# A change to a kernel

A Trainium2 kernel in Tile. Each change is traced through the code before it is run; then its result is given, and at the end why.

## The inputs

From the reference program:

~~~python
D_MODEL = 1024
BATCH = 1
SEQ = 256
DEPTH = 2
GRID_W = 64
CTX_LEN = 256
D_MIX = D_MODEL
MIX_W = D_MIX // 4
EPS = 1e-6
GLA_HEADS = 4
GLA_DK = MIX_W // GLA_HEADS // 2
GLA_DV = MIX_W // GLA_HEADS
GLA_RANK = 16
GLA_GATE_NORM = 16.0
GLA_CHUNK = 16
RET_HEADS = 4
RET_DK = MIX_W // RET_HEADS
RET_DV = MIX_W // RET_HEADS
RET_CHUNK = 64
ROPE_BASE = 10000.0
S5_GROUP_CH = 16
S5_GROUPS = MIX_W // S5_GROUP_CH
S5_STATE = 64
DN_HEADS = 4
DN_DK = MIX_W // DN_HEADS
DN_DV = MIX_W // DN_HEADS
DN_CONV = 5
DN_CHUNK = 64
N_EXPERTS = 16
N_GROUPS = 4
EXPERTS_PER_GROUP = N_EXPERTS // N_GROUPS
TOP_K = 2
D_FF_EXPERT = D_MODEL // 2
N_MOD = 6
D_IN = sum(IN_SIZES)
F32 = jnp.float32
kernel_name = 'hybrid_dit_gla_ret_s5_gdn_moe'
~~~

The reference program's inputs, by name, type and shape:

~~~text
x: float32 [1, 256, 1024]
c: float32 [1, 1024]
ctx: float32 [1, 256, 1024]
c_ctx: float32 [1024]
w_ada: float32 [2, 1024, 6144]
b_ada: float32 [2, 6144]
norm_g: float32 [2, 2, 1024]
w_in: float32 [2, 1024, 3120]
w_out: float32 [2, 1024, 1024]
gla_gk_w: float32 [2, 2, 16, 128]
gla_gk_b: float32 [2, 2, 128]
ret_decay_logit: float32 [2, 2, 4]
s5_lambda_re: float32 [2, 2, 16, 64]
s5_lambda_im: float32 [2, 2, 16, 64]
s5_log_dt: float32 [2, 2, 16]
s5_b_re: float32 [2, 16, 64, 16]
s5_b_im: float32 [2, 16, 64, 16]
s5_c_re: float32 [2, 16, 16, 64]
s5_c_im: float32 [2, 16, 16, 64]
s5_d: float32 [2, 256]
s5_glu_w: float32 [2, 256, 256]
s5_glu_b: float32 [2, 256]
dn_conv_w: float32 [2, 5, 768]
dn_a_log: float32 [2, 2, 4]
dn_dt_bias: float32 [2, 2, 4]
router_w: float32 [1024, 16]
router_b: float32 [16]
moe_w_gate: float32 [2, 16, 1024, 512]
moe_w_up: float32 [2, 16, 1024, 512]
moe_w_down: float32 [2, 16, 512, 1024]
final_norm_g: float32 [1024]
~~~

## The kernel

This version passes the check below. Parts that the changes do not touch are left out, as marked.

~~~python
import numpy as np
import concourse.bass as bass
import concourse.tile as tile
from concourse import mybir
F32 = mybir.dt.float32
F32R = mybir.dt.float32r
BF16 = mybir.dt.bfloat16
I32 = mybir.dt.int32
AF = mybir.ActivationFunctionType
ALU = mybir.AluOpType
AX = mybir.AxisListType
PSUM = bass.MemoryType.PSUM
D = 1024
T = 512
LC = 256
EPS = 1e-6
FLOOR = -43.0
def shape_consts():
    c = {}
    p = np.arange(128)
    u, r = p[:, None], p[None, :]
    c["ident"] = (u == r).astype(np.float32)
# ... lines 23 to 67 left out
EARLY = ("ident", "eps", "ones", "pick")
class Consts:
    def __init__(self, nc, pool, src):
        self.nc, self.src, self.at = nc, src, {}
        blocks = self.blocks()
        widths = [sum(v.shape[1] for n, v in blocks.items() if (n in EARLY) == e) for e in (True, False)]
        self.t = [pool.tile([128, w], F32, name=f"consts{i}") for i, w in enumerate(widths)]
        at = [0, 0]
        for n, v in blocks.items():
            i = int(n not in EARLY)
            self.at[n] = (i, at[i], at[i] + v.shape[1])
            at[i] += v.shape[1]
    @staticmethod
    def blocks():
        b = shape_consts()
        return {n: b[n] for n in sorted(b, key=lambda n: n not in EARLY)}
    def load(self, i):
        a = self.t[0].shape[1]
        self.nc.sync.dma_start(self.t[i], self.src[:, a:] if i else self.src[:, :a])
    def __getitem__(self, k):
        i, a, b = self.at[k]
        return self.t[i][:, a:b]
    @staticmethod
    def array():
        return np.ascontiguousarray(np.concatenate(list(Consts.blocks().values()), axis=1).astype(np.float32))
class K:
    def __init__(self, tc, C, ps, u, sm, ring):
        self.tc, self.nc, self.C, self.ps, self.up, self.sm, self.rp = tc, tc.nc, C, ps, u, sm, ring
        self.eps = C["eps"]
        self.track = "a"
        self.cls, self.at, self.phase = 0, {}, 0
    def bank(self, name, track=None):
        t = track or self.track
        return self.ps.tile([128, 512], F32, name="ps_" + name, tag=t, bufs=BANKS[t])
    def u(self, name, n=1024, track=None):
        t = track or self.track
        return self.up.tile([128, 1024], F32, name=name, tag=t, bufs=TILES[t])[:, :n]
    def order(self, i):
        t = self.tc
        self.at[self.cls] = t.cur_priority
        self.cls = i = i + self.phase
        t.cur_priority = self.at.setdefault(i, int(100000 * i))
    def ring(self, name="ring", which=0):
        return self.rp.tile([128, 2048], F32, name=name, tag=f"ring{which}", bufs=RINGS[which])
    def parts(self, src, name, track="w"):
        n = int(np.prod(src.shape[1:]))
        out = []
        for x in ("hi", "lo"):
            t = self.u(f"{name}_{x}", n, track).bitcast(F32R)[:src.shape[0]]
            if len(src.shape) == 3:
                t = t.rearrange("p (a n) -> p a n", a=src.shape[1])
            out.append(t)
        self.nc.scalar.activation(out[0], src, AF.Copy)
        self.nc.vector.tensor_tensor(out[1], src, out[0].bitcast(F32), ALU.subtract)
        return out
    def exp_ln(self):
        self.tc.keep_in_program_order(self.nc.scalar.preload_act_table_set("natural_log_exp_and_others"))
    def s(self, name, shape, bufs=1):
        return self.sm.tile(shape, F32, name=name, tag=name, bufs=bufs)
def sigmoid(nc, t):
    nc.scalar.activation(t, t, AF.Ln, bias=1.0)
    nc.scalar.activation(t, t, AF.Exp, scale=-1.0)
def gla(k, qT, kT, v, zT, gkw, t0):
    nc, C = k.nc, k.C
    nt = 4 - t0
    q0 = t0 * 128
    NQ = nt * 128
    la = k.u("gla_la").rearrange("p (t n) -> p t n", t=4)
    for half in range(2):
        lo = k.bank("gla")
# ... lines 138 to 164 left out
    S = [{}, {}]
# ... lines 166 to 183 left out
    A = []
# ... lines 185 to 187 left out
    AD = k.u("gla_AD", 4 * nt * 32).rearrange("p (h t r) -> p h t r", h=4, t=nt)
    def level(lv, track=None):
# ... lines 190 to 220 left out
        xs = [level(lv) if lv > 1 else (qT, kT[:, q0:]) for lv in lvs]
# ... lines 222 to 289 left out
def ret(k, qT, kT, v, dlog, t0):
    nc, C = k.nc, k.C
    nt = 4 - t0
    NQ = nt * 128
# ... lines 294 to 319 left out
        pv = p.rearrange("p (a n) -> p a n", a=2)
        xs = x[:, :, o:o + 256]
# ... lines 322 to 327 left out
    for half in range(2):
# ... lines 329 to 335 left out
    S = [{}, {}]
# ... lines 337 to 357 left out
    A = []
# ... lines 359 to 396 left out
def tri_inverse(nc, N, G, X, P):
    def view(t, row, col, n, nr, ncol, step):
        return bass.AP(tensor=t.tensor, offset=t.offset + col * 32 + row,
                       ap=[list(t.ap[0]), [step, n], [32, ncol], [1, nr]])
    nc.vector.tensor_scalar(view(G, 1, 0, 16, 1, 1, 66), view(N, 1, 0, 16, 1, 1, 66), -1.0, None, op0=ALU.mult)
    for b in (2, 4, 8):
        nb = 16 // b
        step = 2 * b * 33
        C, A = view(N, b, 0, nb, b, b, step), view(G, 0, 0, nb, b, b, step)
        B, O = view(G, b, b, nb, b, b, step), view(G, b, 0, nb, b, b, step)
# ... lines 407 to 416 left out
    def dot(eng, out, left, right, nr, ncol, nk, scratch):
        pv = scratch[:, :ncol * nr * nk].rearrange("p (c r k) -> p c r k", c=ncol, r=nr)
        eng.tensor_tensor(pv, left.rearrange("p k r -> p r k")[:, None].to_broadcast([128, ncol, nr, nk]),
                          right[:, :, None].to_broadcast([128, ncol, nr, nk]), ALU.mult)
        if eng is nc.vector:
            eng.tensor_reduce(out, pv, op=ALU.add, axis=AX.X)
        else:
            while nk > 2:
                nk //= 2
                eng.tensor_tensor(pv[:, :, :, :nk], pv[:, :, :, :nk], pv[:, :, :, nk:2 * nk], ALU.add)
            eng.tensor_tensor(out, pv[:, :, :, 0], pv[:, :, :, 1], ALU.add)
# ... lines 428 to 434 left out
def dn(k, dram, xs, cw, gab, prm, t0):
    nc, C = k.nc, k.C
    nt = 4 - t0
    NQ = nt * 128
# ... lines 439 to 474 left out
    def in_rows(y):
        r = k.u("dn_rows")
        for half in range(2):
            p = k.bank("dn")
            for t in range(2):
                for hp in range(2):
                    tt = 2 * half + t
                    o = (2 * t + hp) * 128
                    nc.tensor.transpose(p[:, o:o + 128], y[:, hp, tt * 128:(tt + 1) * 128], C["ident"])
            nc.scalar.activation(r[:, half * 512:half * 512 + 512], p, AF.Copy)
        return r.rearrange("p (t h n) -> p t h n", t=4, h=4)
# ... lines 486 to 509 left out
    pv = p[:, :128].rearrange("p (a t n) -> p a t n", a=4, t=4)
# ... lines 511 to 519 left out
    nb, later, first = t1[:, :, :8], t1[:, :, 8:12], t1[:, :, 12:]
# ... lines 521 to 535 left out
    be = k.s("dn_be", [128, 4, 8])
# ... lines 537 to 550 left out
        pv = p.rearrange("p (q r) -> p q r", q=16)
# ... lines 552 to 579 left out
    ktb, xl = xx[:, :512], xx[:, 512:].rearrange("p (t h r) -> p t h r", t=4, h=4)
# ... lines 581 to 602 left out
        k.track = "a"
    k.order(k.tune["inv"])
    N, G = k.u("dn_N"), k.u("dn_G")
# ... lines 606 to 608 left out
    X = k.u("dn_X")
    X, gb = X[:, :512], X[:, 512:]
    P = [p[:, i:i + 1024] for p in (k.ring("dn_P", 1), k.ring("dn_P", 1)) for i in (0, 1024)]
# ... lines 612 to 621 left out
        k.track = "a"
# ... lines 623 to 643 left out
    xl = xl.rearrange("p t h r -> p (t h) r")
    xe, gq = (x.rearrange("p (q r) -> p q r", q=16) for x in (xx[:, :512], gb))
# ... lines 646 to 651 left out
    pv, xv = (x.rearrange("p (t h) r -> p t h r", t=4) for x in (p, xe))
# ... lines 653 to 669 left out
    for d in range(2):
        f = slice(4 * d, 4 * d + 4)
        VB = vr if d else k.u("dn_VB").rearrange("p (t h n) -> p t h n", t=4, h=4)
        KO.append(kr if d else KO0)
        for out, src, fac, eng in ((KE, kr, eg[:, 0], nc.vector), (VB, vr, be, nc.gpsimd), (KO[d], kr, eg[:, 1], nc.gpsimd)):
# ... lines 675 to 685 left out
        for half in range(2):
# ... lines 687 to 754 left out
    for n in range(8):
        for d in range(2):
# ... lines 757 to 759 left out
            S = sbd[d][n % 2]
# ... lines 761 to 803 left out
def cmul(nc, eng, o, a, b, tmp, neg_im=False):
    eng.tensor_tensor(o[0], a[0], b[0], ALU.mult)
    eng.tensor_tensor(tmp, a[1], b[1], ALU.mult)
    eng.tensor_tensor(o[0], o[0], tmp, ALU.subtract)
    eng.tensor_tensor(o[1], a[0], b[1], ALU.mult)
    eng.tensor_tensor(tmp, a[1], b[0], ALU.mult)
    if neg_im:
        nc.vector.scalar_tensor_tensor(o[1], o[1], -1.0, tmp, op0=ALU.mult, op1=ALU.subtract)
    else:
        eng.tensor_tensor(o[1], o[1], tmp, ALU.add)
def s5_steps(k, lam):
# ... lines 815 to 817 left out
    def w(i):
        return sm[:, i]
    TWO_PI = 6.283185307179586
# ... lines 821 to 858 left out
    for _ in range(3):
# ... lines 860 to 867 left out
def s5(k, dram, dramk, st, get, bc, dskip, gw, gb, t0):
# ... lines 869 to 874 left out
    k.track = "b"
# ... lines 876 to 882 left out
        hi = [pw[:, i, n:n + 1].to_broadcast([128, n, 16]) for i in range(2)]
# ... lines 884 to 887 left out
        pv = pw[:, i].rearrange("p n g -> p g n")
# ... lines 889 to 899 left out
    def spread(eng, name, h, src, a0, pp, neg):
        gs = slice(8 * h, 8 * h + 8)
        o = [k.u(name).rearrange("p (g t c) -> p g t c", g=8, t=8) for _ in range(2)]
        tm = k.u("s5_tm").rearrange("p (g t c) -> p g t c", g=8, t=8)
        cmul(nc, eng, o, [src[:, a0 + i, gs, None].to_broadcast([128, 8, 8, 16]) for i in range(2)],
             [pp[:, i, gs, :, None].to_broadcast([128, 8, 8, 16]) for i in range(2)], tm, neg_im=neg)
        return o
    def matrices(h):
        F = spread(e, "s5_F", h, bbv, 0, pin, False)
# ... lines 909 to 918 left out
        E = spread(v, "s5_E", h, bcv, 2, pout, True)
# ... lines 920 to 945 left out
    W = [k.u("s5_W").rearrange("p (g n) -> p g n", g=16) for _ in range(2)]
    R = k.u("s5_R")
# ... lines 948 to 954 left out
    for n in (1, 2, 4, 8, 16, 32):
        m = min(n, 63 - n)
        cmul(nc, e, [W[i][:, :, n + 1:n + 1 + m] for i in range(2)], [W[i][:, :, 1:m + 1] for i in range(2)],
             [W[i][:, :, n:n + 1].to_broadcast([128, 16, m]) for i in range(2)], tw[:, :, :m])
    yield
    k.track = "b"
# ... lines 961 to 969 left out
    for h in range(2):
        inj, E, Tm = M0 if h == 0 else matrices(1)
        hs = slice(8 * h, 8 * h + 8)
        I = k.u("s5_I").rearrange("p (a g n) -> p a g n", a=2, g=8)
# ... lines 974 to 987 left out
        v.tensor_tensor(I[:, 0], I[:, 0], t[:, 0], ALU.add)
        v.tensor_tensor(I[:, 1], I[:, 1], t[:, 1], ALU.subtract)
        for i in range(2):
            v.tensor_tensor_scan(t[:, i].rearrange("p g n -> p (g n)"), R[:, 512 * h:512 * h + 512],
# ... lines 992 to 995 left out
        e.tensor_tensor(t[:, 1], w[0], t[:, 1], ALU.mult)
        for i, op in ((0, ALU.subtract), (1, ALU.add)):
            v.tensor_tensor(w[i][f, :, 1:], t[f, i, :, :63], I[f, i, :, :63], op)
            x, y1, z1 = (a.rearrange("p g (e n) -> p g e n", e=2) for a in (w[i][b], t[b, i], I[b, i]))
# ... lines 1000 to 1006 left out
        pv = p[:, :8 * nch].rearrange("p (g n) -> p g n", g=8)
# ... lines 1008 to 1025 left out
    k.track = "b"
# ... lines 1027 to 1040 left out
        v.tensor_scalar(x, p[:, :n], gb[:, o:o + 1], FLOOR, op0=ALU.add, op1=ALU.max)
        nc.scalar.activation(x, x, AF.Exp, scale=-1.0)
        sigmoid(nc, x)
        v.tensor_tensor(out[:, o].rearrange("p (n s) -> p s n", s=8), yt[:, o], x.rearrange("p (s n) -> p s n", s=8),
                        ALU.mult)
    yield out
SECTIONS = dict(gq=(0, 128), gk=(128, 256), gv=(256, 512), gg=(512, 768), gz=(768, 800), rq=(800, 1056), rk=(1056, 1312),
                rv=(1312, 1568), rg=(1568, 1824), su=(1824, 2080), dq=(2080, 2336), dk=(2336, 2592), dv=(2592, 2848),
                dg=(2848, 3104), ab=(3104, 3120))
LOADS = (("dk",), ("gz", "ab"), ("dv",), ("dq",), ("gv",), ("gq", "gk"), ("su",), ("rk",), ("rq",), ("rv",), ("gg",), ("dg",),
         ("rg",))
BIG, CAP_BIG, CAP = 6, 128, 64
PARTS = ((3, 6, 3), (8, 0, 0))
VIA = 15
ROWS = CAP * VIA + (CAP_BIG - CAP) * BIG
GROUPS = [(0,)] + [(BIG + 2 * i, i + 1, BIG + 2 * i + 1) for i in range(BIG - 1)]
KEPT = ("gz", "gv", "gqk", "rk", "rv", "rq", "gg", "dg", "rg")
def width(load):
    return sum(SECTIONS[n][1] - SECTIONS[n][0] for n in load)
def small_params(a):
    def per_part(x):
        x = np.asarray(x)
        return np.moveaxis(x.reshape(-1, 128), 1, 0)
    def everywhere(x):
        x = np.asarray(x).reshape(1, -1)
        return np.broadcast_to(x, (128, x.size))
# ... lines 1067 to 1077 left out
    lam = [np.asarray(a[n]).transpose(1, 3, 0, 2) for n in ("s5_lambda_re", "s5_lambda_im")]
    lam.append(np.repeat(np.asarray(a["s5_log_dt"]).transpose(1, 0, 2)[:, None], 64, 1))
    blocks["lam"] = np.stack(lam, 2).reshape(128, 96)
    for i in range(2):
# ... lines 1082 to 1098 left out
def arrays(a):
# ... lines 1100 to 1105 left out
    w = a["w_in"].reshape(2, 8, 128, 3120)
    for j, load in enumerate(LOADS):
        cols = np.concatenate([w[..., SECTIONS[n][0]:SECTIONS[n][1]] for n in load], -1)
        out[f"w_in{j}"] = cols.transpose(0, 2, 1, 3).reshape(2, 128, -1)
# ... lines 1110 to 1112 left out
    d = a["moe_w_down"].reshape(32, 4, 128, 2, 512).transpose(0, 3, 2, 1, 4).reshape(32, 2, 128, 2048)
    out["w_moe"] = np.concatenate([g, u, d], 1)
    gk = np.zeros((2, 33, 256), np.float32)
    gk[:, :16, :128] = a["gla_gk_w"][:, 0]
# ... lines 1117 to 1120 left out
    for n in ("s5_b_re", "s5_b_im"):
        bc.append(np.tile(a[n].transpose(0, 2, 1, 3).reshape(2, 64, 256), (1, 2, 1)))
    for n in ("s5_c_re", "s5_c_im"):
        bc.append(np.tile(a[n].transpose(0, 3, 1, 2).reshape(2, 64, 256), (1, 2, 1)))
# ... lines 1125 to 1127 left out
def mods(k, P, sc, w, mod, layer, part):
# ... lines 1129 to 1139 left out
    nc.vector.tensor_tensor(mod[:, 4 * part:4 * part + 4], q[:, :8].rearrange("p (a b) -> p a b", b=2),
                            P["b_ada"][:, o:o + 4][:, :, None].to_broadcast([128, 4, 2]), ALU.add)
def rstd(k, xT, lo, hi):
    nc, C = k.nc, k.C
    n = hi - lo
    p = k.bank("rstd")
    for r in range(4):
        sq = k.u("sq", 2 * n).rearrange("p (a n) -> p a n", a=2)
        nc.scalar.activation(sq, xT.t[r].rearrange("p (a n) -> p a n", a=2)[:, :, lo:hi], AF.Square)
        for e in range(2):
            j = 2 * (r % 2) + e
# ... lines 1151 to 1160 left out
    def __init__(self, k, name, n, track="w", dt=F32):
        self.n, self.per = n, 1024 // n
        self.t = [k.u(name, track=track).bitcast(dt) for _ in range(8 // self.per)]
    def __call__(self, i, a=0, b=None):
        o = (i % self.per) * self.n
        return self.t[i // self.per][:, o + a:o + (self.n if b is None else b)]
def modulate(k, xT, g, mod, shift, lo, parts):
    nc = k.nc
    n = T - lo
    A = k.s("mod_A", [128, 8, 2], bufs=2)
# ... lines 1171 to 1191 left out
def product3(nc, p, x, w, i, n, step=512):
    m = p.shape[-1]
    for a, b in ((0, 0), (0, 1), (1, 0)):
        for o in range(0, m, step):
            c = slice(o, min(o + step, m))
            nc.tensor.matmul(p[:, c], x[a], w[b][:, c], start=i + a + b + o == 0, stop=i == n - 1 and a == 1,
                             skip_group_check=True)
def project(k, hT, w, load, t0, take, ready=()):
    nc = k.nc
    name = load[0]
    ready = list(ready)
    def parts(src):
        if ready:
            return ready.pop(0)
        k.order(k.tune["split"])
        q = k.parts(src, "wi")
        k.order(k.tune["proj"])
        return q
    def done(*a):
        k.order(k.tune["take"])
        take(*a)
        k.order(k.tune["proj"])
    if name in ("gv", "rv"):
        ws = []
# ... lines 1216 to 1243 left out
def mixers(k, I, P, S, modulated, load_w, between, layer):
    nc, C = k.nc, k.C
    t0 = 2 * layer
    NQ = T - t0 * 128
# ... lines 1248 to 1283 left out
    def proj(name, w=None, ready=()):
        j = [name in load for load in LOADS].index(True)
        project(k, hT, load_w(j) if w is None else w, LOADS[j], t0, take, ready)
    def kept(name, n=1024):
        t = k.u("k_" + name, n)
        nc.sync.dma_start(t, keep[name][:, :n])
        return t
    def two(t):
        return t.rearrange("p (a n) -> p a n", a=2)
    def four(t):
        return t.rearrange("p (t n) -> p t n", t=4)
    def s5_in():
        return got["su"].rearrange("p (h s n) -> p h s n", h=2, s=8)
    def glu_w():
        gw = k.u("glu_w", 512)
        nc.sync.dma_start(gw, I["glu_w"][layer])
        return gw.rearrange("p (h n) -> p h n", h=2)
# ... lines 1301 to 1306 left out
    k.track = "b"
# ... lines 1308 to 1323 left out
        k.track = "a"
        next(m_dn)
        k.track = "b"
# ... lines 1327 to 1340 left out
    k.track = "a"
# ... lines 1342 to 1347 left out
    k.track = "b"
# ... lines 1349 to 1356 left out
    k.track = "a"
    o_dn = norm_gate(k, o_d, two(kept("dg", 2 * NQ)))
    k.order(u["gla"])
    k.track = "b"
    o_gla = norm_gate(k, o, two(kept("gg", 2 * NQ)))
    k.order(u["ret"])
    k.track = "a"
# ... lines 1364 to 1366 left out
    return [o_gla, o_ret, o_s5, o_dn]
def out_project(k, ws, mix, xT, mod, t0):
    nc = k.nc
    q0 = t0 * 128
# ... lines 1371 to 1390 left out
def route(k, h2, P, nt, by_load):
# ... lines 1392 to 1394 left out
    x, sel, ms, oh1, oh2, rank, t = (buf[:, i * 64:i * 64 + nt * 16].rearrange("p (t e) -> p t e", t=nt)
                                     for i in range(7))
# ... lines 1397 to 1400 left out
    pv = p[:, :nt * 16].rearrange("p (t e) -> p t e", t=nt)
# ... lines 1402 to 1410 left out
    v.tensor_scalar(x, pv, FLOOR, None, op0=ALU.max)
# ... lines 1412 to 1423 left out
    def first_max(o, src, w):
        n = src.shape[-1]
        mb = m[:, :, None].to_broadcast([128, nt, n])
        v.tensor_reduce(m, src, op=ALU.max, axis=AX.X)
        v.tensor_tensor(o, src, mb, ALU.is_equal)
        v.tensor_tensor(o, o, w[:, None].to_broadcast([128, nt, n]), ALU.mult)
        v.tensor_reduce(m, o, op=ALU.max, axis=AX.X)
        v.tensor_tensor(o, o, mb, ALU.is_equal)
# ... lines 1432 to 1439 left out
    pv = k.bank("route")[:, :(nt + 1) * 16].rearrange("p (t e) -> p t e", e=16)
# ... lines 1441 to 1446 left out
    mxi = k.sm.tile([128, 1], I32, name="rt_mxi", tag="rt_mxi")
# ... lines 1448 to 1463 left out
    big = k.u("rt_big").rearrange("p (t a e) -> p t a e", t=4, a=16)
    sq = big[:, 0]
    l = k.u("rt_l")
    key, place, base, slots, last = (l[:, i * 16:i * 16 + 16] for i in range(5))
# ... lines 1468 to 1475 left out
    order = k.sm.tile([128, 16], I32, name="rt_order", tag="rt_order")
# ... lines 1477 to 1479 left out
    v.tensor_reduce(rby, big, op=ALU.add, axis=AX.X)
    v.tensor_scalar(base, place, float(BIG), float(CAP_BIG - CAP), op0=ALU.min, op1=ALU.mult)
    v.scalar_tensor_tensor(base, place, float(CAP), base, op0=ALU.mult, op1=ALU.add)
    v.tensor_scalar(slots, place, float(BIG), float(CAP_BIG - CAP), op0=ALU.is_lt, op1=ALU.mult)
    v.tensor_scalar(slots, slots, float(CAP), None, op0=ALU.add)
    v.tensor_tensor(key, cnt, slots, ALU.subtract)
    v.tensor_reduce(mx, key, op=ALU.max, axis=AX.X)
    v.tensor_scalar(mx, mx, 0.0, None, op0=ALU.max)
# ... lines 1488 to 1490 left out
    v.tensor_tensor(t, cw, ok, ALU.mult)
    v.tensor_tensor(cwo, cw, t, ALU.subtract)
    v.scalar_tensor_tensor(rank, pv[:, :nt], -1.0, base[:, None].to_broadcast([128, nt, 16]), op0=ALU.add, op1=ALU.add)
    v.tensor_scalar(rank, rank, float(ROWS - 1), None, op0=ALU.min)
    v.tensor_scalar(last, place, float(VIA), None, op0=ALU.is_lt)
    v.tensor_tensor(ok, ok, last[:, None].to_broadcast([128, nt, 16]), ALU.mult)
# ... lines 1497 to 1500 left out
    wm = k.s("rt_wm", [128, 2, 4])[:, :, :nt]
    for i, oh in enumerate((oh1, oh2)):
        for o, src in ((r, rank), (wm, ok)):
            v.tensor_tensor(t, oh, src, ALU.mult)
            v.tensor_reduce(o[:, i], t, op=ALU.add, axis=AX.X)
    v.tensor_tensor(wm, wm, s, ALU.mult)
    slot = k.sm.tile([128, 2, 4], I32, name="rt_slot", tag="rt_slot")
    v.tensor_copy(slot[:, :, :nt], r)
    return rsel, cwo, mxi, cw, rby, order, slot, wm, wl
def token_rows(k, h2, nt):
    nc, C = k.nc, k.C
    hi, lo = [], []
    for t in range(nt):
        a, b = k.u("h2_hi", track="a"), k.u("h2_lo", track="a")
        hi.append(a.bitcast(F32R))
        lo.append(b.bitcast(F32R))
        for half in range(2):
            p = k.bank("moe", "a")
            for i in range(4):
                nc.tensor.transpose(p[:, i * 128:(i + 1) * 128], h2(4 * half + i, t * 128, (t + 1) * 128), C["ident"])
            c = slice(512 * half, 512 * half + 512)
            nc.scalar.activation(hi[t][:, c], p, AF.Copy)
            nc.vector.tensor_tensor(lo[t][:, c], p, a[:, c], ALU.subtract)
    return hi, lo
def overflow(k, I, h2, xT, mod, cwo, mxi, nt, layer):
    nc, C = k.nc, k.C
    q0 = T - nt * 128
    def add(acc, t):
        c = q0 + t * 128
        s = 1 if c < LC else 0
        for half in range(2):
            p = k.bank("moe")
            for i in range(4):
                o = 512 * half + 128 * i
                nc.tensor.transpose(p[:, i * 128:(i + 1) * 128], acc[:, o:o + 128], C["ident"])
            for i in range(4):
                m = 4 * half + i
                x = xT(m, c, c + 128)
                nc.vector.scalar_tensor_tensor(x, p[:, i * 128:(i + 1) * 128], mod[:, 40 + m, s:s + 1], x, op0=ALU.mult,
                                               op1=ALU.add)
    n = nc.values_load(mxi[:1], min_val=0, max_val=T)
    with k.tc.If(n > 0):
        NT = nt * 128
        acc = [k.u("ov_acc") for _ in range(nt)]
        wt = [k.u("ov_w", track="w") for _ in range(2)]
        for a in acc:
            nc.gpsimd.memset(a, 0.0)
        with k.tc.For_i(0, 16, 1) as e:
            def chunk(i):
                return I["w_moe"][bass.ds(e + 16 * layer, 1), i].rearrange("a p (j n) -> p (a j) n", j=4)
            act = []
            for f in range(4):
                ps = []
                for i in (0, 2):
                    w = wt[i // 2].rearrange("p (j n) -> p j n", j=8)
                    for h in range(2):
                        nc.sync.dma_start(w[:, 4 * h:4 * h + 4], chunk(i + h)[:, :, f * 128:f * 128 + 128])
                    ps.append(k.bank("moe")[:, :NT])
                    for j in range(8):
                        nc.tensor.matmul(ps[-1], w[:, j], h2(j), start=j == 0, stop=j == 7)
                if f % 2 == 0:
                    act.append(k.u("ov_act"))
                a = act[-1][:, (f % 2) * NT:(f % 2 + 1) * NT]
                nc.scalar.activation(a, ps[0], AF.Silu)
                nc.vector.tensor_tensor(a, a, ps[1], ALU.mult)
            for half in range(2):
                c = slice(512 * half, 512 * half + 512)
                for h in range(2):
                    w = wt[h].rearrange("p (j n) -> p j n", j=2)
                    nc.sync.dma_start(w, chunk(4 + half)[:, 2 * h:2 * h + 2])
                    for t in range(nt):
                        p = k.bank("moe")
                        for f in range(2):
                            o = f * NT + t * 128
                            nc.tensor.matmul(p, act[h][:, o:o + 128], w[:, f], start=f == 0, stop=f == 1)
                        nc.vector.scalar_tensor_tensor(acc[t][:, c], p, cwo[:, t, 0:1], acc[t][:, c], op0=ALU.mult,
                                                       op1=ALU.add)
            tmp = k.u("ov_tmp", 64).rearrange("p (t e) -> p t e", t=4)[:, :nt]
            nc.vector.tensor_copy(tmp[:, :, :15], cwo[:, :, 1:])
            nc.vector.tensor_copy(cwo[:, :, :15], tmp[:, :, :15])
        for t in range(nt):
            add(acc[t], t)
class Experts:
    def __init__(self, k, acts):
        self.k, self.nc, self.acts = k, k.nc, acts
    def weights(self, e, i, src):
        k, nc = self.k, self.nc
        if e % 2 == 0:
            w = k.ring("w_moe", i % 2)
            nc.sync.dma_start(w, src)
            return lambda b: w[:, 512 * b:512 * b + 512]
        ws = [k.u("w_moe", track="w") for _ in range(2)]
        for h, w in enumerate(ws):
            nc.sync.dma_start(w, src[:, 1024 * h:1024 * h + 1024])
        return lambda b: ws[b // 2][:, b % 2 * 512:b % 2 * 512 + 512]
    def gather(self, sel, n, hi, lo):
        k, nc = self.k, self.nc
        nt = len(hi)
        xs = [k.u("xe", 4 * n, track="b") for _ in range(2)]
        for m in range(0, 8, 2):
            p = k.bank("gather", self.acts[0])[:, :2 * n]
            for i in range(2):
                ms = slice((m + i) * 128, (m + i + 1) * 128)
                for j, rows in enumerate(hi + lo):
                    nc.tensor.matmul(p[:, i * n:(i + 1) * n], rows[:, ms], sel[j % nt], start=j == 0, stop=j == 2 * nt - 1)
            x = xs[m // 4][:, m % 4 * n:(m % 4 + 2) * n]
            if m % 4:
                nc.scalar.activation(x, p, AF.Copy)
            else:
                nc.vector.tensor_copy(x, p)
        return lambda i, a, b: xs[i // 4][:, i % 4 * n + a:i % 4 * n + b]
    def inward(self, x, cap, weight):
        k, nc = self.k, self.nc
        if cap == 64:
            p = k.bank("up", "p")
            out = [p[:, :256], p[:, 256:]]
        else:
            out = [k.bank("up", "p") for _ in range(2)]
        for j in range(2):
            for half in range(2):
                w = weight(2 * j + half)
                for i in range(4):
                    kw = dict(start=half + i == 0, stop=half * 4 + i == 7, skip_group_check=True)
                    if cap == 64:
                        for c in range(2):
                            nc.tensor.matmul(out[j][64 * c:64 * c + 64], x(4 * half + i),
                                             w(i)[:, 256 * c:256 * c + 256], **kw)
                    else:
                        nc.tensor.matmul(out[j], x(4 * half + i), w(i), **kw)
        return out
    def between(self, pg, pu, cap):
        k, nc, C = self.k, self.nc, self.k.C
        n = 4 * cap
        act = k.u("act", n)
        nc.scalar.activation(act, pg, AF.Silu)
        nc.vector.tensor_tensor(act, act, pu, ALU.mult)
        p = k.bank("actT", self.acts[1])
        for f in range(n // 128):
            nc.tensor.transpose(p[:, f * 128:(f + 1) * 128], act[:, f * 128:(f + 1) * 128], C["ident"])
        aT = k.u("actT", n)
        nc.scalar.activation(aT, p[:, :n], AF.Copy)
        if cap == 64:
            return [aT[:, f * 128 + 64 * c:f * 128 + 64 * c + 64] for c in range(2) for f in range(2)]
        return [aT[:, f * 128:f * 128 + 128] for f in range(4)]
    def outward(self, aT, cap, ds):
        k, nc = self.k, self.nc
        y = k.u("y", 8 * cap)
        if cap == 64:
            p = k.bank("down", self.acts[2])
            for i in range(4):
                for half in range(2):
                    nc.tensor.matmul(p[64 * half:64 * half + 64], aT[i], ds[half](i), start=i == 0, stop=i == 3)
            nc.vector.tensor_copy(y, p)
        else:
            for half in range(2):
                p = k.bank("down", self.acts[2])
                for i in range(4):
                    nc.tensor.matmul(p, aT[i], ds[half](i), start=i == 0, stop=i == 3)
                o = y[:, 512 * half:512 * half + 512]
                if half:
                    nc.vector.tensor_copy(o, p)
                else:
                    nc.scalar.activation(o, p, AF.Copy)
        return y
    def back(self, sel, w):
        k, nc, C = self.k, self.nc, self.k.C
        nt = sel.shape[1]
        s = k.u("back", nt * 128).rearrange("p (t a s) -> p t a s", t=nt, a=2)
        nc.vector.tensor_tensor(s, sel.bitcast(F32)[:, :, None].to_broadcast([128, nt, 2, 64]),
                                w[:, :, None, None].to_broadcast([128, nt, 2, 64]), ALU.mult)
        p = k.bank("back", self.acts[1])
        for t in range(nt):
            nc.tensor.transpose(p[:, t * 128:(t + 1) * 128], s[:, t].rearrange("p a s -> p (a s)"), C["ident"])
        b = k.u("backT", nt * 128)
        nc.vector.tensor_copy(b, p[:, :nt * 128])
        return b
def selection(k, sel, ranks, cap):
    s = [128] + list(sel.shape[1:])
    k.nc.vector.tensor_tensor(sel, k.C["row_f"][:, None, None, :cap].to_broadcast(s), ranks[:, :, :, None].to_broadcast(s),
                              ALU.is_equal)
def moe(k, I, P, S, h2, xT, mod, between):
    nc, C = k.nc, k.C
    nt = 4
    k.track = "b"
    rsel, cwo, mxi, cw, rby, order, slot, wm, wl = route(k, h2, P, nt, True)
    hi, lo = token_rows(k, h2, nt)
    X = Experts(k, "aba")
    def gather(group):
        n = sum(CAP_BIG if r < BIG else CAP for r in group)
        sel = k.u("sel", nt * n).bitcast(F32R).rearrange("p (t s) -> p t s", t=nt)
        at, o = {}, 0
        for r in sorted(group):
            c = CAP_BIG if r < BIG else CAP
            at[r] = (o, o + c)
            o += c
        bigs, small = [r for r in group if r < BIG], sorted(r for r in group if r >= BIG)
        for r in bigs:
            selection(k, sel[:, :, None, slice(*at[r])], (rby if r else rsel)[:, :, r:r + 1], CAP_BIG)
        if small:
            o = at[small[0]][0]
            selection(k, sel[:, :, o:].rearrange("p t (g s) -> p t g s", s=CAP), rby[:, :, small[0]:small[-1] + 1], CAP)
        x = X.gather([sel[:, t] for t in range(nt)], n, hi, lo)
        return [(r, at[r][1] - at[r][0], lambda i, a=at[r]: x(i, *a), sel[:, :, slice(*at[r])]) for r in group]
    first = [X.weights(0, i, I["w_moe"][0, i]) for i in range(6)]
    todo = gather(GROUPS[0])
    overflow(k, I, h2, xT, mod, cwo, mxi, nt, 0)
    _, at = nc.values_load_multi_w_load_instructions(order[:1, 1:], engines=(mybir.EngineType.SP,), min_val=0, max_val=15)
    turn = [r for group in GROUPS for r in group]
    def weight(r, i):
        if not r:
            return first[i]
        return X.weights(turn.index(r), i, I["w_moe"][bass.ds(at[r - 1], 1), i].rearrange("a p n -> p (a n)"))
    groups = list(GROUPS[1:])
    before = []
    pu = X.inward(todo[0][2], todo[0][1], lambda i: weight(todo[0][0], i))
    for e in range(16):
        r, cap, _, sel = todo.pop(0)
        aT = X.between(*pu, cap)
        if len(todo) < 2 and groups:
            todo += gather(groups.pop(0))
        ds = [weight(r, 4 + half) for half in range(2)]
        if todo:
            pu = X.inward(todo[0][2], todo[0][1], lambda i: weight(todo[0][0], i))
        y = X.outward(aT, cap, ds)
        if e == 15:
            back = X.back(sel, wl)
            k.exp_ln()
            k.order(7)
            between(PARTS[0][2], True)
            k.order(6)
            break
        o = CAP * r + (CAP_BIG - CAP) * min(r, BIG)
        if cap == CAP:
            for half in range(2):
                nc.scalar.dma_start(S["Y"][o:o + cap, 512 * half:512 * half + 512], y[64 * half:64 * half + 64])
        else:
            nc.scalar.dma_start(S["Y"][o:o + cap], y)
        if e == 14:
            for t in range(nt):
                ya, yb = k.u("ya", track="a"), k.u("yb", track="a")
                for i, o in ((0, ya), (1, yb)):
                    nc.gpsimd.indirect_dma_start(out=o, out_offset=None, in_=S["Y"],
                                                 in_offset=bass.IndirectOffsetOnAxis(ap=slot[:, i, t:t + 1], axis=0))
                nc.scalar.activation(ya, ya, AF.Copy, scale=wm[:, 0, t:t + 1])
                nc.vector.scalar_tensor_tensor(ya, yb, wm[:, 1, t:t + 1], ya, op0=ALU.mult, op1=ALU.add)
                before.append(ya)
    ps = [k.bank("last", "aaaabbpp"[m]) for m in range(8)]
    for m in range(4):
        for half in range(2):
            hs = slice(64 * half, 64 * half + 64)
            nc.tensor.matmul(ps[4 * half + m], y[hs, m * 128:(m + 1) * 128], back[hs], start=True, stop=False,
                             skip_group_check=True)
    for t in range(nt):
        for m, p in enumerate(ps):
            nc.tensor.matmul(p[:, t * 128:(t + 1) * 128], before[t][:, m * 128:(m + 1) * 128], C["ident"], start=False,
                             stop=True, skip_group_check=True)
    for s in (1, 0):
        a, b = (0, LC) if s else (LC, T)
        for m, p in enumerate(ps):
            x = xT(m, a, b)
            nc.vector.scalar_tensor_tensor(x, p[:, a:b], mod[:, 40 + m, s:s + 1], x, op0=ALU.mult, op1=ALU.add)
def moe_last(k, I, P, h2, xT, mod):
    nc = k.nc
    nt, NT = 2, 256
    q0 = T - NT
    k.track = "b"
    rsel, cwo, mxi, cw = route(k, h2, P, nt, False)
    hi, lo = token_rows(k, h2, nt)
    X = Experts(k, "bbb")
    def gather(e):
        sel = k.u("sel", nt * 4 * CAP).bitcast(F32R).rearrange("p (t g s) -> p t g s", t=nt, g=4)
        selection(k, sel, rsel[:, :, e:e + 4], CAP)
        x = X.gather([sel[:, t].rearrange("p g s -> p (g s)") for t in range(nt)], 4 * CAP, hi, lo)
        return [(lambda i, a=g * CAP: x(i, a, a + CAP), sel[:, :, g]) for g in range(4)]
    todo = gather(0)
    first = [[X.weights(e, i, I["w_moe"][16 + e, i]) for i in range(n)] for e, n in ((0, 6), (1, 4))]
    overflow(k, I, h2, xT, mod, cwo, mxi, nt, 1)
    ps = [k.bank("last", "a") for _ in range(4)]
    ps = [ps[m // 2][:, m % 2 * NT:(m % 2 + 1) * NT] for m in range(8)]
    def weight(e, i):
        return first[e][i] if e < 2 and i < len(first[e]) else X.weights(e, i, I["w_moe"][16 + e, i])
    pu = X.inward(todo[0][0], CAP, lambda i: weight(0, i))
    for e in range(16):
        _, sel = todo.pop(0)
        aT = X.between(*pu, CAP)
        b = X.back(sel, cw[:, :, e])
        if len(todo) == 2 and e < 12:
            todo += gather(e + 3)
        ds = [weight(e, 4 + half) for half in range(2)]
        if todo:
            pu = X.inward(todo[0][0], CAP, lambda i: weight(e + 1, i))
        y = X.outward(aT, CAP, ds)
        for m in range(4):
            for half in range(2):
                hs = slice(64 * half, 64 * half + 64)
                nc.tensor.matmul(ps[4 * half + m], y[hs, m * 128:(m + 1) * 128], b[hs], start=e + m % 2 == 0, stop=e == 15,
                                 skip_group_check=True)
    k.exp_ln()
    for m, p in enumerate(ps):
        x = xT(m, q0, T)
        nc.vector.scalar_tensor_tensor(x, p, mod[:, 40 + m, 0:1], x, op0=ALU.mult, op1=ALU.add)
def trunk(tc, I, out):
    nc = tc.nc
    from contextlib import ExitStack
    with ExitStack() as st:
        pool = lambda n, b, **kw: st.enter_context(tc.tile_pool(name=n, bufs=b, **kw))
        pp, ring, u, sm = pool("pp", 1), pool("ring", 1), pool("u", 1), pool("sm", 1)
        ps, dr = pool("ps", 1, space=PSUM), pool("dr", 1, space=bass.MemoryType.DRAM)
        nc.scalar.preload_act_table_set("natural_log_exp_and_others")
        shapes = {n: x.shape[1] for n, x in small_params(None).items()}
        P, o = {}, 0
        pt = pp.tile([128, sum(shapes.values())], F32, name="params")
# ... lines 1813 to 1816 left out
        C = Consts(nc, pp, I["consts"])
        C.load(0)
        k = K(tc, C, ps, u, sm, ring)
        def load(src, n=2048, which=0, queue=nc.sync):
            w = k.ring(which=which)
            queue.dma_start(w[:, :n], src)
            return w
        def rows(src):
            x = Rows(k, "xT", T, "b")
            for i, t in enumerate(x.t):
                nc.sync.dma_start(t, src[:, 1024 * i:1024 * i + 1024])
            return x
        xT = rows(I["xT"])
        mod = [pp.tile([128, 48, 2], F32, name=f"mod{i}") for i in range(2)]
        S = dict(dram=[dr.tile([128, 1024], F32, name=f"scratch{i}") for i in range(4)],
                 dram5=[dr.tile([16, 8, 240], F32, name=f"scratch5{i}") for i in range(2)],
                 xT=dr.tile([128, 4096], F32, name="xT_kept"),
                 keep=[{n: dr.tile([128, 1024], F32, name=f"keep_{n}{i}") for n in KEPT} for i in range(2)],
                 Y=dr.tile([ROWS, 1024], F32, name="Y"))
        S["s5"] = s5_steps(k, P["lam"].rearrange("p (a g) -> p a g", a=3))
        sc = pp.tile([128, 8, 32], F32, name="sc")
# ... lines 1838 to 1843 left out
        nc.vector.tensor_tensor(sc[:, :, :2], cv.rearrange("p (i s) -> p i s", s=2), cs.rearrange("p (i s) -> p i s", s=2),
                                ALU.mult)
        assert 4 + sum(map(sum, PARTS)) == 24
        todo = [(i, j) for i in range(2) for j in range(12)]
        def condition(first=False, both=False):
            i, j = todo.pop(0)
            src = [I["w_ada"][12 * i + j, h] for h in range(2)]
            if first and j == 3:
                w = [[k.u("w_ada", track="w") for _ in range(2)] for _ in src]
                for ts, x in zip(w, src):
                    for a, t in enumerate(ts):
                        nc.sync.dma_start(t, x[:, 1024 * a:1024 * a + 1024])
                w = [[t[:, o:o + 512] for t in ts for o in (0, 512)] for ts in w]
            else:
                w = [load(x, which=h * (first or both)) for h, x in enumerate(src)]
                w = [[t[:, 512 * i:512 * i + 512] for i in range(4)] for t in w]
            mods(k, P, sc, w, mod[i], i, j)
        for _ in range(4):
            condition(True)
        for layer in range(2):
# ... lines 1864 to 1866 left out
            def load_w(j):
                late = layer and LOADS[j][0] in ("dk", "gz", "dv", "dq")
                n = 8 * width(LOADS[j])
                return load(I[f"w_in{j}"][layer], n, queue=nc.gpsimd if late else nc.sync)[:, :n].rearrange("p (i n) -> p i n", i=8)
            def between(n, both=False):
                for _ in range(n):
                    condition(both=both)
            def modulated():
                k.track = "a"
                return modulate(k, xT, g[:, layer, 0], mod[layer], 0, 0, True)
            if layer:
                for i, t in enumerate(xT.t):
                    nc.sync.dma_start(S["xT"][:, 1024 * i:1024 * i + 1024], t)
            mix = mixers(k, I, P, S, modulated, load_w, between, layer)
            ws = [load(I["w_out"][4 * layer + i], which=i % 2).rearrange("p (i n) -> p i n", i=8) for i in range(4)]
            xT = rows(S["xT"] if layer else I["xT"])
            out_project(k, ws, mix, xT, mod[layer], t0)
# ... lines 1884 to 1892 left out
        k.track = "b"
# ... lines 1894 to 1900 left out
TUNE = (
# ... lines 1902 to 1906 left out
TILES = dict(a=9, b=12, w=12)
BANKS = dict(a=4, b=2, p=2)
RINGS = (3, 3)
def build(nc, shapes):
    I = {n: nc.dram_tensor("in_" + n, list(s), F32, kind="ExternalInput").ap() for n, s in shapes.items()}
    out = nc.dram_tensor("out", [128, 2048], F32, kind="ExternalOutput").ap()
    with tile.TileContext(nc, schedule_with_timeline_sim=True) as tc:
        trunk(tc, I, out)
def kernel(**inputs):
    import concourse.bacc as bacc
    from concourse.bass_utils import run_bass_kernel_spmd
    arr = arrays(inputs)
    nc = bacc.Bacc("TRN2", target_bir_lowering=False, num_devices=1)
    build(nc, {n: x.shape for n, x in arr.items()})
    r = run_bass_kernel_spmd(nc, [{"in_" + n: x for n, x in arr.items()}], core_ids=[0])
    o = r.results[0]["out"]
    return np.ascontiguousarray(o.reshape(128, 8, 256).transpose(2, 1, 0).reshape(1, 256, 1024))
~~~

## The check

Each version is built for the chip and then run in the instruction-level simulator with its race detector on. The run must end, and the outputs must be finite and agree with the reference within bounds. A version can fail by a data race, a semaphore race, a deadlock, NaN or inf, wrong values, a read of memory that it has not written, or a refusal by the build. The simulator fills memory that was never written with NaN and refuses most reads of bytes that still belong to an earlier tile. Tile gives a tile its slot at its first write; tiles of one tag take their slots in the order in which the code first writes them, while other ready work may be reordered; a deadlock over slots is found when the kernel is built.

## Change 1, to the kernel above

~~~diff
--- before.py
+++ after.py
@@ -1050,7 +1050,7 @@
 LOADS = (("dk",), ("gz", "ab"), ("dv",), ("dq",), ("gv",), ("gq", "gk"), ("su",), ("rk",), ("rq",), ("rv",), ("gg",), ("dg",),
          ("rg",))
 BIG, CAP_BIG, CAP = 6, 128, 64
-PARTS = ((3, 6, 3), (8, 0, 0))
+PARTS = ((6, 6, 0), (8, 0, 0))
 VIA = 15
 ROWS = CAP * VIA + (CAP_BIG - CAP) * BIG
 GROUPS = [(0,)] + [(BIG + 2 * i, i + 1, BIG + 2 * i + 1) for i in range(BIG - 1)]
@@ -1583,32 +1583,57 @@
 class Experts:
     def __init__(self, k, acts):
         self.k, self.nc, self.acts = k, k.nc, acts
-    def weights(self, e, i, src):
+    def weights(self, i, src, home=0, cap=64):
         k, nc = self.k, self.nc
-        if e % 2 == 0:
-            w = k.ring("w_moe", i % 2)
-            nc.sync.dma_start(w, src)
+        if home:
+            ws = [k.u("w_moe", track="w") for _ in range(2)]
+            for h, w in enumerate(ws):
+                nc.sync.dma_start(w, src[:, 1024 * h:1024 * h + 1024])
+            return lambda b: ws[b // 2][:, b % 2 * 512:b % 2 * 512 + 512]
+        w = k.ring("w_moe", i % 2)
+        nc.sync.dma_start(w, src)
+        if cap == 64:
             return lambda b: w[:, 512 * b:512 * b + 512]
-        ws = [k.u("w_moe", track="w") for _ in range(2)]
-        for h, w in enumerate(ws):
-            nc.sync.dma_start(w, src[:, 1024 * h:1024 * h + 1024])
-        return lambda b: ws[b // 2][:, b % 2 * 512:b % 2 * 512 + 512]
-    def gather(self, sel, n, hi, lo):
+        his, lo = [], w.bitcast(F32R)
+        for h in range(2):
+            c = slice(1024 * h, 1024 * h + 1024)
+            t = k.u("w_hi", track="w")
+            his.append(t.bitcast(F32R))
+            nc.scalar.activation(his[-1], w[:, c], AF.Copy)
+            nc.vector.tensor_tensor(lo[:, c], w[:, c], t, ALU.subtract)
+        return lambda b: (his[b // 2][:, b % 2 * 512:b % 2 * 512 + 512], lo[:, 512 * b:512 * b + 512])
+    def gather(self, sel, n, hi, lo, big=0):
         k, nc = self.k, self.nc
         nt = len(hi)
-        xs = [k.u("xe", 4 * n, track="b") for _ in range(2)]
+        m0 = n - big
+        per = min(8, 1024 // m0) if m0 else 8
+        xs = [k.u("xe", per * m0, track="b") for _ in range(8 // per)] if m0 else []
+        if big:
+            xh, xl = k.u("xe_hi", track="w"), k.u("xe_lo", track="w").bitcast(F32R)
+            xr = xh.bitcast(F32R)
         for m in range(0, 8, 2):
             p = k.bank("gather", self.acts[0])[:, :2 * n]
             for i in range(2):
                 ms = slice((m + i) * 128, (m + i + 1) * 128)
                 for j, rows in enumerate(hi + lo):
                     nc.tensor.matmul(p[:, i * n:(i + 1) * n], rows[:, ms], sel[j % nt], start=j == 0, stop=j == 2 * nt - 1)
-            x = xs[m // 4][:, m % 4 * n:(m % 4 + 2) * n]
-            if m % 4:
-                nc.scalar.activation(x, p, AF.Copy)
-            else:
-                nc.vector.tensor_copy(x, p)
-        return lambda i, a, b: xs[i // 4][:, i % 4 * n + a:i % 4 * n + b]
+            pv = p.rearrange("p (i s) -> p i s", i=2)
+            if big:
+                c = slice(m * big, (m + 2) * big)
+                o = [x[:, c].rearrange("p (i s) -> p i s", i=2) for x in (xr, xh, xl)]
+                nc.scalar.activation(o[0], pv[:, :, :big], AF.Copy)
+                nc.vector.tensor_tensor(o[2], pv[:, :, :big], o[1], ALU.subtract)
+            if m0:
+                x = xs[m // per][:, m % per * m0:(m % per + 2) * m0].rearrange("p (i s) -> p i s", i=2)
+                if m % 4:
+                    nc.scalar.activation(x, pv[:, :, big:], AF.Copy)
+                else:
+                    nc.vector.tensor_copy(x, pv[:, :, big:])
+        def block(i, a, b):
+            if b <= big:
+                return tuple(x[:, i * big + a:i * big + b] for x in (xr, xl))
+            return xs[i // per][:, i % per * m0 + a - big:i % per * m0 + b - big]
+        return block
     def inward(self, x, cap, weight):
         k, nc = self.k, self.nc
         if cap == 64:
@@ -1626,8 +1651,11 @@
                             nc.tensor.matmul(out[j][64 * c:64 * c + 64], x(4 * half + i),
                                              w(i)[:, 256 * c:256 * c + 256], **kw)
                     else:
-                        nc.tensor.matmul(out[j], x(4 * half + i), w(i), **kw)
+                        self.product(out[j], x(4 * half + i), w(i), half + i == 0, half * 4 + i == 7)
         return out
+    def product(self, o, x, w, start, stop):
+        for a, b in ((0, 0), (1, 0), (0, 1)):
+            self.nc.tensor.matmul(o, x[a], w[b], start=start and a + b == 0, stop=stop and b == 1, skip_group_check=True)
     def between(self, pg, pu, cap):
         k, nc, C = self.k, self.nc, self.k.C
         n = 4 * cap
@@ -1637,11 +1665,14 @@
         p = k.bank("actT", self.acts[1])
         for f in range(n // 128):
             nc.tensor.transpose(p[:, f * 128:(f + 1) * 128], act[:, f * 128:(f + 1) * 128], C["ident"])
-        aT = k.u("actT", n)
-        nc.scalar.activation(aT, p[:, :n], AF.Copy)
+        aT = k.u("actT", n if cap == 64 else 2 * n)
         if cap == 64:
+            nc.scalar.activation(aT, p[:, :n], AF.Copy)
             return [aT[:, f * 128 + 64 * c:f * 128 + 64 * c + 64] for c in range(2) for f in range(2)]
-        return [aT[:, f * 128:f * 128 + 128] for f in range(4)]
+        hi, lo = (aT.bitcast(F32R)[:, i:i + n] for i in (0, n))
+        nc.scalar.activation(hi, p, AF.Copy)
+        nc.vector.tensor_tensor(lo, p, aT[:, :n], ALU.subtract)
+        return [(hi[:, f * 128:f * 128 + 128], lo[:, f * 128:f * 128 + 128]) for f in range(4)]
     def outward(self, aT, cap, ds):
         k, nc = self.k, self.nc
         y = k.u("y", 8 * cap)
@@ -1655,7 +1686,7 @@
             for half in range(2):
                 p = k.bank("down", self.acts[2])
                 for i in range(4):
-                    nc.tensor.matmul(p, aT[i], ds[half](i), start=i == 0, stop=i == 3)
+                    self.product(p, aT[i], ds[half](i), i == 0, i == 3)
                 o = y[:, 512 * half:512 * half + 512]
                 if half:
                     nc.vector.tensor_copy(o, p)
@@ -1699,17 +1730,17 @@
         if small:
             o = at[small[0]][0]
             selection(k, sel[:, :, o:].rearrange("p t (g s) -> p t g s", s=CAP), rby[:, :, small[0]:small[-1] + 1], CAP)
-        x = X.gather([sel[:, t] for t in range(nt)], n, hi, lo)
+        x = X.gather([sel[:, t] for t in range(nt)], n, hi, lo, CAP_BIG * len(bigs))
         return [(r, at[r][1] - at[r][0], lambda i, a=at[r]: x(i, *a), sel[:, :, slice(*at[r])]) for r in group]
-    first = [X.weights(0, i, I["w_moe"][0, i]) for i in range(6)]
+    first = [X.weights(i, I["w_moe"][0, i], cap=CAP_BIG) for i in range(6)]
     todo = gather(GROUPS[0])
     overflow(k, I, h2, xT, mod, cwo, mxi, nt, 0)
     _, at = nc.values_load_multi_w_load_instructions(order[:1, 1:], engines=(mybir.EngineType.SP,), min_val=0, max_val=15)
-    turn = [r for group in GROUPS for r in group]
     def weight(r, i):
         if not r:
             return first[i]
-        return X.weights(turn.index(r), i, I["w_moe"][bass.ds(at[r - 1], 1), i].rearrange("a p n -> p (a n)"))
+        return X.weights(i, I["w_moe"][bass.ds(at[r - 1], 1), i].rearrange("a p n -> p (a n)"),
+                         cap=CAP_BIG if r < BIG else CAP)
     groups = list(GROUPS[1:])
     before = []
     pu = X.inward(todo[0][2], todo[0][1], lambda i: weight(todo[0][0], i))
@@ -1773,12 +1804,12 @@
         x = X.gather([sel[:, t].rearrange("p g s -> p (g s)") for t in range(nt)], 4 * CAP, hi, lo)
         return [(lambda i, a=g * CAP: x(i, a, a + CAP), sel[:, :, g]) for g in range(4)]
     todo = gather(0)
-    first = [[X.weights(e, i, I["w_moe"][16 + e, i]) for i in range(n)] for e, n in ((0, 6), (1, 4))]
+    first = [[X.weights(i, I["w_moe"][16 + e, i], e % 2) for i in range(n)] for e, n in ((0, 6), (1, 4))]
     overflow(k, I, h2, xT, mod, cwo, mxi, nt, 1)
     ps = [k.bank("last", "a") for _ in range(4)]
     ps = [ps[m // 2][:, m % 2 * NT:(m % 2 + 1) * NT] for m in range(8)]
     def weight(e, i):
-        return first[e][i] if e < 2 and i < len(first[e]) else X.weights(e, i, I["w_moe"][16 + e, i])
+        return first[e][i] if e < 2 and i < len(first[e]) else X.weights(i, I["w_moe"][16 + e, i], e % 2)
     pu = X.inward(todo[0][0], CAP, lambda i: weight(0, i))
     for e in range(16):
         _, sel = todo.pop(0)
~~~

### Trace

1. The diff, hunk by hunk.
 - `PARTS`: the layer-0 counts go from (3, 6, 3) to (6, 6, 0).
 - `weights`: the signature becomes `(i, src, home=0, cap=64)`. With `home` it takes two tag "w" tiles. Otherwise it takes one ring tile, and for `cap` 128 it also takes two "w" tiles `w_hi` and splits the weight in place into hi and lo.
 - `gather`: gains `big`; the big expert's columns go to two new "w" tiles `xe_hi` and `xe_lo`, the rest to tag "b" tiles `xe`.
 - `inward` and `outward`: a cap-128 product becomes three F32R matmuls through `product`.
 - `between`: a cap-128 `actT` tile becomes 1024 wide and holds hi and lo.
 - `moe`: passes `big` and `cap` and drops `turn`; odd turns no longer use "w" for plain weights.
 - `moe_last`: passes `e % 2` as `home`.

2. `PARTS`. The assertion `4 + sum(map(sum, PARTS)) == 24` gives 4 + 12 + 8 = 24, as before. `between(PARTS[0][2], True)` now runs its loop zero times. The readers of the other two entries are in a left-out part of `trunk` or `mixers`. The order of `todo` does not change, so each `condition` call still takes the next (layer, part).

3. `gather` shapes.
 - Group (0,): n = 128, `big` = 128, m0 = 0. `xs` is empty and `if m0` is false.
 - Group (6, 1, 7): `sorted` puts rank 1 at 0:128, rank 6 at 128:192, rank 7 at 192:256. So n = 256, `big` = 128, m0 = 128, `per` = 8, and `xs` is one tile of 1024.
 - For m = 6, `c` = 768:1024 in the big tiles, and 6*128 to 8*128 in `xs`. All are within 1024.
 - In `block`, rank 1 has b = 128 <= 128 and returns the pair; rank 7 at i = 7 reads 896+64 to 896+128.
 - `moe_last`: `big` = 0, m0 = 256, `per` = 4, two `xs` tiles, as before; `b <= 0` never holds.

4. Operands.
 - `nc.scalar.activation(o[0], pv[:, :, :big], AF.Copy)` reads PSUM and writes SBUF. The subtraction has one PSUM input and one SBUF input. The Trainium skill's PSUM page limits a VectorE instruction to one PSUM tensor input, and this keeps to it.
 - In `weights`, `lo[:, c]` overwrites `w[:, c]` elementwise at the same addresses, after the ScalarE copy has read them. Tile tracks both accesses to that ring tile. `tensor_tensor` has no 2-port mode by the skill's VectorE page, so the exact overlap runs in one pass.
 - Cap-128 matmuls get F32R on both sides and cap-64 ones F32 on both sides. `weight` picks `cap` by `r < BIG`, and rank 0's six weights are made with `cap=CAP_BIG`, so tuples meet only tuples.

5. Accumulation flags. In `product`, the start is only at pair (0,0) of `half + i == 0`, and the stop is at pair (0,1) of the last trip. In `inward` each `out[j]` is a whole bank, 512 columns, so the clearing of the zero region touches no other group. `outward` also uses one bank per half. This closes.

6. `between` at cap 128: n = 512, so `k.u("actT", 1024)` covers the tile. `hi` is 0:512, `lo` is 512:1024, and `aT[:, :n]` in the subtraction is the hi part just written by `activation(hi, p, AF.Copy)`. `p` is a full 512-wide bank. No slot count changes here.

7. Slots of tag "w", `TILES = dict(a=9, b=12, w=12)`. Does the setup before rank 0 fit in 12?
 - `first = [X.weights(i, I["w_moe"][0, i], cap=CAP_BIG) for i in range(6)]`: each call writes one ring tile (i even to ring0, odd to ring1, three each, exactly `RINGS = (3, 3)`) and two `w_hi` tiles.
 - Running the loop: i = 0 writes w_hi tiles 1 and 2; i = 1 writes 3 and 4; i = 3 writes 7 and 8; i = 5 writes 11 and 12. The twelve slots are all occupied, assuming that nothing older still holds one.
 - The writes happen inside `weights` (`nc.scalar.activation(his[-1], w[:, c], AF.Copy)`), before the next statement in code order.

8. The next statement is `todo = gather(GROUPS[0])`. With `big` = 128 it takes `xh, xl = k.u("xe_hi", track="w"), k.u("xe_lo", track="w")`, the 13th and 14th "w" tiles of this stretch. Their first writes are the ScalarE copy and the VectorE subtraction at m = 0. The 13th can get a slot only when one of the twelve `w_hi` tiles is released.

9. Who releases a `w_hi` tile?
 - Tiles of `first[0]` to `first[3]` are last read in `pu = X.inward(todo[0][2], todo[0][1], ...)`, by `self.product(out[j], x(4 * half + i), w(i), ...)`. There `w[0]` is the `his` slice and `x[0]`, `x[1]` are slices of `xe_hi` and `xe_lo`.
 - Tiles of `first[4]` and `first[5]` are read in `outward` of rank 0, which needs `aT` from `between`, which needs `pu`.
 - So the last readers of all twelve tiles depend on `xe_hi` and `xe_lo`, and these wait for a release after such a reader. That is a cycle.

10. Can another order break the cycle? First writes in one tag follow the code order, so `xe_hi` cannot take a slot before the twelve `w_hi` tiles. If a `w_hi` write is itself delayed, by an older "w" tile or a ring slot, `xe_hi` is delayed with it. Older "w" tiles would only make it tighter: `Rows` defaults to `track="w"`, and the line that builds `h2` is left out, so that is not counted. Priorities from `k.order` do not reorder first writes within a tag. The `overflow` block comes later in code and its `ov_w` tiles, tag "w" too, would queue behind.

11. Was this present before? The earlier `weights(0, i, ...)` had `e % 2 == 0`, so all six first weights lived in rings only, and `gather` took only tag "b" for `xe`. No "w" slot was held across the gather. The count is new.

12. `moe_last`: e = 0 uses six ring tiles with `home` 0, e = 1 uses four pairs, 8 "w" tiles, as in the previous code; `cap` defaults to 64, so no split happens. This place is unchanged.

13. Weighing. Operands, shapes and matmul flags close in steps 3 to 6, so tracing itself meets nothing that a rule on the page refuses. The "w" cycle in steps 7 to 9 holds on every schedule: 14 tiles must be live together and 12 slots exist. A deadlock over slots is found when the kernel is built, before any value is computed. The forecast is a deadlock in layer 0's `moe`, at the first write of `xe_hi`.

Verdict before the run: it deadlocks (chance of passing: 3 in 100).

### Result

The version deadlocked.

~~~text
DeadlockException: Deadlock detected!
Tile w_hi_5153 (needed by I-5154, InstActivation from kernel.py::1602) is waiting for a slot of tag 'w' of pool 'u' (bufs=12); all of that tag's slots are held by h2_4913, h2_4914, h2_4915, h2_4916, w_hi_5121, w_hi_5124, w_hi_5129, w_hi_5132, w_hi_5137, w_hi_5140, w_hi_5145, w_hi_5148.
If the tiles on a line above must be live at the same time, raise bufs= for their tag or give some of them another tag.
  line 1951, in kernel: build(nc, {n: x.shape for n, x in arr.items()})
  line 1944, in build: with tile.TileContext(nc, schedule_with_timeline_sim=True) as tc:
~~~

## Trying a fix

Steps 7 to 10 found it. The eight held `w_hi` tiles belong to `first[0]` to `first[3]`, and `w_hi_5153` is the first of `first[4]`; four `h2` tiles, read until `overflow`, bring the stop earlier than `xe_hi`. The split has to wait until each weight is used.

~~~diff
--- before.py
+++ after.py
@@ -1595,4 +1595,7 @@
         if cap == 64:
             return lambda b: w[:, 512 * b:512 * b + 512]
+        return self.split(w)
+    def split(self, w):
+        k, nc = self.k, self.nc
         his, lo = [], w.bitcast(F32R)
         for h in range(2):
@@ -1733,5 +1736,7 @@
         x = X.gather([sel[:, t] for t in range(nt)], n, hi, lo, CAP_BIG * len(bigs))
         return [(r, at[r][1] - at[r][0], lambda i, a=at[r]: x(i, *a), sel[:, :, slice(*at[r])]) for r in group]
-    first = [X.weights(i, I["w_moe"][0, i], cap=CAP_BIG) for i in range(6)]
+    first = [k.ring("w_moe", i % 2) for i in range(6)]
+    for i, w in enumerate(first):
+        nc.sync.dma_start(w, I["w_moe"][0, i])
     todo = gather(GROUPS[0])
     overflow(k, I, h2, xT, mod, cwo, mxi, nt, 0)
@@ -1739,5 +1744,5 @@
     def weight(r, i):
         if not r:
-            return first[i]
+            return X.split(first[i])
         return X.weights(i, I["w_moe"][bass.ds(at[r - 1], 1), i].rearrange("a p n -> p (a n)"),
                          cap=CAP_BIG if r < BIG else CAP)
~~~

Before the end of `overflow`, tag "w" now holds four `h2`, two `xe` and two `ov_w` tiles, 8 of 12. Later, two `xe` tiles and at most four `w_hi` tiles must be live together. The six early loads still fill the rings exactly, and each weight is split once. `moe_last` is untouched. The remaining risk is in values or left-out lines with the new `PARTS`, which the deadlock hid, and it looks small. Chance of passing: 87 in 100.

The patched version was refused by the build.

~~~text
DOES NOT COMPILE: [INTERNAL_ERROR] [NCC_INLA001] Unhandled exception with message: === BIR verification failed ===
Reason: Instruction output is consumed by FP32r matmult I-5635 but is not rounded to FP32r
Instruction: I-5125
Opcode: DMACopy
Instruction Source: (DMACopy: I-5125)Source Kernel "kernel:"File "kernel.py",line 1740
Output index: 0
Argument AP:
Access Pattern: [[2048,128],[1,2048]]
Offset: 0
Memory Location: {w_moe_5119}@SB<0,41056>(128x8192)#Internal DebugInfo: <w_moe_5119||[128, 2048]>
[cut]
~~~

### A second try, on top of the first

The first try cured the slot deadlock: the run got past scheduling, and a fault that the deadlock hid now shows. DMACopy I-5125 fills all 2048 columns of `w_moe_5119`, an early ring load of `first`. FP32r matmult I-5635 consumes that memory without rounding by the DMA. The rest of the message is cut. In `split`, `lo = w.bitcast(F32R)` puts the remainder over the loaded weight, and `product` reads it. The later subtraction writes F32R, but the verifier still holds the DMA to be a producer. This line comes from change 1; ranks 1 to 5 use it too. The repair has to put `lo` into a tile that only F32R results write. `k.parts` already makes such a pair. `xe_lo`, `w_hi` and `actT` have no DMA write.

~~~diff
--- before.py
+++ after.py
@@ -1597,13 +1597,6 @@
         return self.split(w)
     def split(self, w):
-        k, nc = self.k, self.nc
-        his, lo = [], w.bitcast(F32R)
-        for h in range(2):
-            c = slice(1024 * h, 1024 * h + 1024)
-            t = k.u("w_hi", track="w")
-            his.append(t.bitcast(F32R))
-            nc.scalar.activation(his[-1], w[:, c], AF.Copy)
-            nc.vector.tensor_tensor(lo[:, c], w[:, c], t, ALU.subtract)
-        return lambda b: (his[b // 2][:, b % 2 * 512:b % 2 * 512 + 512], lo[:, 512 * b:512 * b + 512])
+        ws = [self.k.parts(w[:, 1024 * h:1024 * h + 1024], "w_moe") for h in range(2)]
+        return lambda b: [t[:, b % 2 * 512:b % 2 * 512 + 512] for t in ws[b // 2]]
     def gather(self, sel, n, hi, lo, big=0):
         k, nc = self.k, self.nc
~~~

Every tile that a cap-128 matmul reads is now written by F32R results alone, and the DMA fills a ring tile that only the split reads. A split weight takes four tag "w" tiles instead of two. The peak is two `xe` tiles plus eight for the two `ds` weights, 10 of 12; before `overflow` it stays 8. No pool grows. Wrong values or a further refusal hidden until now remain possible, but the arithmetic is unchanged. Chance of passing: 88 in 100.

The patched version passed the check.

The run confirms that no tag runs out of slots, that the build accepts the operands and that the outputs agree; the patched version was not run on a chip. The patch cures both faults and keeps the hi and lo products and the new `PARTS`. It gives up splitting the six early weights ahead of `gather` and `overflow`, and a split now takes four tag "w" tiles. All cap-128 weights pass through `split`, so no other place is left to mend.

## Why change 1 failed

The deciding rule comes from the text of the check: a tile gets its slot at its first write, and the tiles of one tag are first written in code order. A tile may therefore wait only for readers that need no later tile of that tag. Before the change the six early weights lay in the rings alone, so tag "w" held only `h2` across the gather and had room for `ov_w`.

The second rule comes from the build's refusal: a load from a kernel input that writes the tile of an FP32r matmul's operand must round to FP32r, and such a plain F32 load counts as a writer even where a rounded result overwrites it. Before the change the cap-128 products read the loaded weights as F32, from ring tiles or, at odd turns, from tag "w" tiles, so the rule did not reach those loads.

On a chip. The build stops while the instructions are being ordered, so no program exists and nothing reaches a chip.

The trace in hindsight. Steps 7 to 10 decided the deadlock. Step 11, "No "w" slot was held across the gather", is false: four `h2` tiles were. The 14 tiles of step 13 already exceed the 12 slots, but the count leaves out `h2`: at the first writes of the `xe` pair it would be 4 + 12 + 2 = 18. Step 13, "at the first write of `xe_hi`", is false: the wait is at the ninth `w_hi`. Step 7 rested on the assumption that nothing older held a slot, and step 10 left `h2` uncounted because its building line is left out; the message settles both. Step 4 checked the order and the addresses of the write over `w`, but not that the build counts the F32 load as a writer of an F32R operand; the first try kept that write and was refused for it. The matmul flags of step 5 and the `actT` layout of step 6 stand unchanged in the patched version, which passed.

To carry over. When a change prepares tiles ahead of their use, add every older live tile of that tag to the new ones, in first-write order, up to the first reader that can release one; include tiles that a later block such as `overflow` still reads. Give an F32R operand a tile whose every writer rounds to F32R; a plain F32 load does not.
